# A change to a kernel

A Trainium2 kernel in Tile. Each change is traced through the code before it is run; then its result is given, and at the end why.

## The inputs

From the reference program:

~~~python
D_MODEL = 1024
BATCH = 1
SEQ = 512
DEPTH = 2
N_EVEN = (DEPTH + 1) // 2
N_ODD = DEPTH // 2
EPS = 1e-6
NEG_INF = -1e30
Q_BLOCK = 128
FOX_WIDTH = D_MODEL // 2
FOX_HEAD_DIM = 64
FOX_HEADS = FOX_WIDTH // FOX_HEAD_DIM
SC_WIDTH = D_MODEL - FOX_WIDTH
SC_GROUPS = SC_WIDTH // 64
SC_K = 3
AB_IN = 3 * FOX_WIDTH + FOX_HEADS + 3 * SC_WIDTH
LRU_WIDTH = D_MODEL
LRU_BW = 256
LRU_BLOCKS = LRU_WIDTH // LRU_BW
RG_CONV_K = 4
RG_C = 8.0
RG_MIN_RAD = 0.9
RG_MAX_RAD = 0.999
MEM_LEN = 256
MEM_HEADS = 4
MEM_HEAD_DIM = D_MODEL // MEM_HEADS
D_FF = ((8 * D_MODEL // 3 + 255) // 256) * 256
D_MIX = D_MODEL
POOL_WIDTH = D_MIX // 4
POOL_WINDOWS = (2, 4, 8, 16)
POOL_GROUP_DIM = POOL_WIDTH // len(POOL_WINDOWS)
NSA_WIDTH = D_MIX - POOL_WIDTH
N_Q_HEADS = 8
HEAD_DIM = NSA_WIDTH // N_Q_HEADS
N_KV_GROUPS = 2
HEADS_PER_GROUP = N_Q_HEADS // N_KV_GROUPS
KV_WIDTH = N_KV_GROUPS * HEAD_DIM
N_BRANCHES = 3
CMP_STRIDE = 16
CMP_BLOCK = 2 * CMP_STRIDE
SLC_BLOCK = 64
WINDOW = 512
def setup_inputs(seed=0):
    out = dict(first_inputs(seed))
    for name, value in second_inputs(seed + 1).items():
        if name != "x":
            out[name + "_2"] = value
    return out
def setup_inputs(seed=0):
    import zlib
    import numpy as np
    out = dict(_drawn_inputs(seed))
    spreads = {}
    factors = {'g_mix_post': 2.668,
     'g_cross_pre': 3.039,
     'g_cross_post': 2.722,
     'g_ffn_pre': 2.776,
     'g_ffn_post': 3.911,
     'c_conv_b': 3.164,
     'c_b_a': 39.359,
     'c_b_i': 8.0,
     'pool_scale_2': 22.623,
     'cmp_pos_k_2': 90.331,
     'cmp_k_w1_2': 2.841,
     'cmp_k_w2_2': 2.874,
     'cmp_pos_v_2': 33.072,
     'ln1_b_2': 3.445,
     'b_gate_2': 2.855}
    for name, (base, spread) in spreads.items():
        noise = np.random.default_rng([zlib.crc32(name.encode()), seed]).standard_normal(out[name].shape)
        drawn = base * np.exp(spread * noise) if base else spread * noise
        out[name] = jnp.asarray(drawn.astype(out[name].dtype))
    for name, factor in factors.items():
        out[name] = (out[name] * factor).astype(out[name].dtype)
    return out
~~~

## The kernel

This version passes the check below. Parts that the changes do not touch are left out, as marked.

~~~python
from contextlib import ExitStack
import numpy as np
import concourse.bass as bass
import concourse.tile as tile
from concourse import mybir
from concourse._compat import with_exitstack
F32 = mybir.dt.float32
F32R = mybir.dt.float32r
AF = mybir.ActivationFunctionType
OP = mybir.AluOpType
AX = mybir.AxisListType
P = 128
T = 512
NT = T // P
D = 1024
ND = D // P
DEPTH = 2
MEM = 256
# ... lines 19 to 24 left out
FOXW = 512
HD2 = 96
# ... lines 27 to 29 left out
AHEAD = 4
LOADS = 2
WBUFS = AHEAD + 4
# ... lines 33 to 39 stand in the diff
def _taps(w):
    w = np.asarray(w)
    return w.reshape(w.shape[0], -1, P).transpose(2, 0, 1).reshape(P, -1)
# ... lines 43 to 46 left out
def _params():
# ... lines 48 to 55 left out
        ent.append(((n,), ND, lambda i, n=n: _cols(i[n][0])))
# ... lines 57 to 78 left out
    at, o = {}, 0
    for key, n, _ in ent:
        at[key] = (o, n)
        o += n
    return ent, at, o
def _kt(name, idx, rows, c0, cn):
# ... lines 85 to 90 stand in the diff
def _pack(order, inp):
    out = np.zeros((len(order), P, UNIT), np.float32)
    for u, key in enumerate(order):
        for name, idx, r, rn, c, cn, to_r, to_c in key:
            out[u, to_r:to_r + rn, to_c:to_c + cn] = inp[name][idx][r:r + rn, c:c + cn]
# ... lines 96 to 98 left out
        self.nc, self.pool, self.src, self.order, self.record = nc, pool, src, order, record
        self.loaded, self.split, self.used = 0, 0, 0
        self.stage, self.parts, self.high, self.held = {}, {}, [], set()
        self.behind = lambda: None
# ... lines 103 to 119 left out
            h = pool.tile([P, UNIT], F32R, tag="wh", bufs=WBUFS, name=f"wh{i}")
            l = pool.tile([P, UNIT], F32R, tag="wl", bufs=WBUFS, name=f"wl{i}")
# ... lines 122 to 129 left out
    def boost(self, n=1):
        if not self.record:
            self._low(self.split - 1)
            self._ahead(self.split + n + LOADS, self.split + n)
# ... lines 134 to 136 left out
    def take(self, key, hold=False, ahead=AHEAD):
        i = self.used
        if hold:
            self.held.add(i)
        if self.record:
            self.order.append(key)
            self._ahead(i + 1, i + 1)
        else:
            assert self.order[i] == key, (i, key, self.order[i])
            self._low(i + ahead - 1)
            self._ahead(i + 1 + ahead + LOADS, i + 1 + ahead)
        self._low(i)
        self.used += 1
        self.behind()
        h, l = self.parts.pop(i)
        return (h, l, i) if hold else (h, l)
    def release(self, units):
        self.held -= {u[2] for u in units}
def _run_all(gen):
    try:
        while True:
            next(gen)
    except StopIteration as e:
        return e.value
def _weave(main, fill, rate):
    due = 0.0
    for _ in main:
        due += rate
        while due >= 1.0:
            due -= 1.0
            next(fill, None)
    for _ in fill:
        pass
# ... lines 170 to 174 left out
    def add(self, gen):
        if next(gen, self) is not self:
            self.live.append(gen)
# ... lines 178 to 180 left out
class _Group:
    def __init__(self, core, keysets, rhs, rows, parts):
        self.c, self.rhs, self.rows, self.parts, self.n = core, rhs, rows, parts, len(keysets)
        self.keys = list(zip(*keysets))
        self.at = [(i, j) for i, keys in enumerate(self.keys) for j in range(_width(keys[0]) // P)]
        self.units, self.pss = {}, None
    def step(self, part, k):
        c = self.c
        self.pss = self.pss or [c.ps() for _ in range(self.n)]
        i, j = self.at[k]
        several = len(self.parts) > 1
        if part == 0 and j == 0:
            self.units[i] = [c.W.take(key, True, 0 if several else AHEAD) for key in self.keys[i]]
        (t0, t1), r = self.parts[part], self.rows[k]
        b = [x[:, t0:t1] for x in self.rhs(k)]
        w = slice(P * j, P * j + P)
        for ps, u in zip(self.pss, self.units[i]):
            c.mm3(ps[:, t0:t1], (u[0][:r, w], u[1][:r, w]), b, k == 0, k == len(self.rows) - 1)
        if part == len(self.parts) - 1 and self.at[k + 1:k + 2] != [(i, j + 1)]:
            c.W.release(self.units.pop(i))
# ... lines 201 to 207 stand in the diff
            self.group = _Group(self.c, [self.keys(m) for m in range(self.grouped)], self.rhs, self.rows, ((0, T),))
        self.group.step(0, self.done)
        self.done += 1
    def early(self, chunks, there):
        c, behind = self.c, [None, None]
        for k in chunks + [None, None]:
            while k is not None and not there(k):
                yield "out"
            yield "out"
            last, ready = behind
            if last is not None:
                c.lo(c.hl[:, last], c.y[:, last], c.hh[:, last])
            if k is not None:
                c.hi(c.hh[:, k], c.y[:, k])
            if ready is not None:
                yield "unit"
                self.step()
            behind = [k, last]
    def full(self):
        if self.grouped:
# ... lines 228 to 239 stand in the diff
                at = [(u, slice(P * j, P * j + P)) for u, key in zip(units, self.keys(m)) for j in range(_width(key) // P)]
                for k in range(K):
                    (wh, wl, _), w = at[k]
                    r = self.rows[k]
                    c.mm3(ps[:, t0:t1], (wh[:r, w], wl[:r, w]), [x[:, t0:t1] for x in self.rhs(k)], k == 0, k == K - 1)
# ... lines 245 to 250 left out
    def add(self, m, src, t0, t1):
        c, act = self.c, self.c.nc.scalar.activation
        if self.parts is None:
            self.parts = [c.t("acc", 2), c.t("sq", 2)]
        if m in (0, ND - 1):
            act(self.parts[m > 0][:, t0:t1], src, AF.Square)
            return
        acc, sq = self.parts[0][:, t0:t1], c.t()[:, t0:t1]
        act(sq, src, AF.Square)
        c.nc.gpsimd.tensor_tensor(acc, acc, sq, op=OP.add)
# ... lines 261 to 264 left out
    def tile(self, m, ps, t0, t1):
        c, nc = self.c, self.c.nc
        y, src = c.y[:, m, t0:t1], ps[:, t0:t1]
        if self.summed:
            nc.vector.scalar_tensor_tensor(y, src, 0.5, y, op0=OP.mult, op1=OP.add)
            self.y2.add(m, y, t0, t1)
        else:
            self.y2.add(m, src, t0, t1)
            nc.scalar.activation(y, src, AF.Copy)
    def sums(self, half):
        self.ps = self.c.ps()
# ... lines 276 to 299 left out
        x, hh, hl = c.x[:, k, t0:t1], c.hh[:, k, t0:t1], c.hl[:, k, t0:t1]
# ... lines 301 to 306 left out
class _LayerNorm:
    def __init__(self, core, g, b, scale=None, out=None):
        self.c, self.g, self.b, self.scale, self.out = core, g, b, scale, out
# ... lines 310 to 312 left out
        x, src = c.x[:, m, t0:t1], ps[:, t0:t1]
# ... lines 314 to 320 left out
            mean = c.ps("Y")
# ... lines 322 to 335 left out
        ps = self.ps = c.ps()
# ... lines 337 to 339 left out
        c, nc, ps = self.c, self.c.nc, self.ps
# ... lines 341 to 350 left out
    def steps(self):
        c, nc = self.c, self.c.nc
        rest = None
        for half, (t0, t1) in enumerate(HALVES):
            R, C = self.RC[half][:, :HALF], self.RC[half][:, HALF:]
# ... lines 356 to 377 left out
class _Core:
    def __init__(self, ctx, tc, w, pv, ramp, xT, memT, out, order, record):
# ... lines 380 to 382 left out
        _, at, npv = _params()
        const = ctx.enter_context(tc.tile_pool(name="const", bufs=1))
        main = ctx.enter_context(tc.tile_pool(name="main", bufs=1))
# ... lines 386 to 390 left out
        self.hh = main.tile([P, ND, T], F32R, name="hh")
        self.hl = main.tile([P, ND, T], F32R, name="hl")
        self.y = main.tile([P, ND, T], F32, name="y")
        pvt = const.tile([P, npv], F32, name="pvt")
        self.pv = lambda *key: pvt[:, at[key][0]:at[key][0] + at[key][1]]
        self.memT, self.ramp = memT, ramp
        xv = xT.rearrange("(c p) t -> p c t", p=P)
        self.W = _Weights(nc, wpool, w, order, record)
        self.bg = _Stages()
        self.W.behind = self.bg.tick
# ... lines 401 to 411 left out
        self.ident = self.pv("ident")
# ... lines 413 to 419 left out
    def t(self, tag="t", bufs=5, w=T, dt=F32):
        return self.tmp.tile([P, w], dt, tag=tag, bufs=bufs, name=tag)
    def s(self, w=8):
        return self.tmp.tile([P, 8], F32, tag="s", bufs=24, name="s")[:, :w]
    def ps(self, tag="ps"):
        return self.psum.tile([P, T], F32, tag=tag, bufs=6 if tag == "ps" else 2, name=tag)
    def lo(self, out, src, hi):
        self.nc.vector.tensor_tensor(out, src, hi.bitcast(F32), op=OP.subtract)
    def hi(self, out, src, scale=1.0):
        self.nc.scalar.activation(out, src, AF.Copy, scale=scale)
    def split(self, h, l, src):
        self.hi(h, src)
        self.lo(l, src, h)
    def cut(self, k):
        self.W.boost()
        self.split(self.hh[:, k], self.hl[:, k], self.y[:, k])
    def mm3(self, ps, a, b, start, stop):
        (ah, al), (bh, bl) = a, b
        mm = self.nc.tensor.matmul
        mm(ps, ah, bh, start=start, stop=False)
        mm(ps, ah, bl, start=False, stop=False)
        mm(ps, al, bh, start=False, stop=stop)
    def h(self, k, rows=P, c0=0, c1=T):
        return self.hh[:rows, k, c0:c1], self.hl[:rows, k, c0:c1]
    def lin(self, keys, rhs, rows, M=P, N=T, tag="ps"):
        ps = None
        k, K = 0, len(rows)
        for key in keys:
            yield "unit"
            ps = ps or self.ps(tag)
            wh, wl = self.W.take(key)
            for j in range(_width(key) // P):
                r = rows[k]
                c = slice(P * j, P * j + M)
                self.mm3(ps[:M, :N], (wh[:r, c], wl[:r, c]), rhs(k), k == 0, k == K - 1)
                k += 1
# ... lines 456 to 461 stand in the diff
        self.nc.vector.tensor_tensor(d.rearrange("p (n q) -> p n q", q=P), self.ident[:, None, :].to_broadcast(shape),
                                     col[:, :, None].to_broadcast(shape), op=OP.mult)
        return d
    def spread(self, d):
        ps = self.ps("Y")[:, :d.shape[-1]]
        self.nc.tensor.matmul(ps, self.ones, d, start=True, stop=True)
# ... lines 468 to 470 left out
    def compact(self, ps, accs, n, j0=0):
# ... lines 472 to 481 left out
        ps = self.ps("Y")
# ... lines 483 to 489 left out
        ps = _run_all(products)
        return ps, r, self.spread(d)
    def keep(self, ps, w=T, tag="R", bufs=2):
        r = self.t(tag, bufs)
        self.nc.scalar.activation(r[:, :w], ps[:, :w], AF.Copy)
        return r
    def prenorm(self, g):
        sums = _Squares(self)
        for c in range(ND):
            x = self.x[:, c]
            self.hi(self.hh[:, c], x, g[:, c:c + 1])
            self.nc.vector.scalar_tensor_tensor(self.hl[:, c], x, g[:, c:c + 1], self.hh[:, c].bitcast(F32),
                                                op0=OP.mult, op1=OP.subtract)
            sums.add(c, x, 0, T)
        return sums.parts
    def join(self, products, post, first, hooks={}):
        for m, ps in products.full():
            if m in hooks:
# ... lines 508 to 514 stand in the diff
        def advance(n):
            nonlocal done
            while done < n:
                next(steps)
# ... lines 519 to 534 stand in the diff
            post.spread(1)
# ... lines 536 to 555 stand in the diff
        nc = self.nc
        def hidden(pg, pu, hh, hl, R):
            th, a, b = self.t(), self.t(), self.t()
            g = pg
            if R is not None:
# ... lines 561 to 572 left out
        R = None
        with self.tc.tile_pool(name="ffn", bufs=1) as pool:
# ... lines 575 to 606 left out
TURN, SCORES, VALUES, FILL = 0, 1, 2, 3
HIGH, EXP = 0, 1
MAX, FACTOR, LOW, AFTER = 0, 1, 2, 3
class _Fill:
    def __init__(self, gen):
        self.gen, self.due = gen, 0.0
        self.kind = next(gen, None)
    def step(self):
        self.kind = next(self.gen, None)
    def units(self):
        while self.due >= 1.0 and self.kind == "unit":
            self.due -= 1.0
            self.step()
    def finish(self):
        while self.kind:
            self.step()
def _pipe(jobs, ready=lambda n: None, fills=()):
    live, n = [], 0
    jobs = list(jobs)
    while n < len(jobs) or live:
        work = []
        for fill, due in fills:
# ... lines 629 to 641 left out
        for _, f in sorted(work, key=lambda w: w[0]):
            f()
        n += 1
# ... lines 645 to 651 stand in the diff
        def start():
# ... lines 653 to 658 stand in the diff
            nc.scalar.activation(p, box["s"][:, :n], AF.Exp, bias=m, accum_out=z)
        def factor():
            p = box["p"]
            nc.vector.reciprocal(r, z)
            if gate is not None:
# ... lines 664 to 672 left out
                turned[:] = [self.pool.tile([P, w], F32R, tag=f"pt{x}", name=f"pt{x}") for x in "hl"]
# ... lines 674 to 683 left out
        for _ in range(self.probs - 4):
# ... lines 685 to 691 left out
    def keys(self, turned, k, q0):
        o = self.stride * k
        return [pt[:, o + q0:o + T] for pt in turned]
# ... lines 695 to 706 left out
def fox(c, state):
    nc = c.nc
    name = "ab_w_in"
    with c.tc.tile_pool(name="fox", bufs=1) as pool:
        vh = pool.tile([P, NT, FOXW], F32R, name="vh")
        vl = pool.tile([P, NT, FOXW], F32R, name="vl")
        kz = [[[pool.tile([P, T], F32R, name=f"kz{i}{a}{x}") for x in "hl"] for a in "ab"] for i in range(2)]
# ... lines 714 to 719 left out
        pv = [c.ps() for _ in range(NT)]
        pf = c.ps()
        f0 = 3 * FOXW
        rows = [P] * ND
# ... lines 724 to 737 left out
            ps = c.ps("Y")
# ... lines 739 to 755 left out
            ps = c.ps("Y")
# ... lines 757 to 767 left out
        ps, r, R = c.factor(state, c.lin(c.lin_keys(name, 0, 0), c.h, rows))
        R = c.keep(R)
        Rs = c.t("R", 2)
        nc.scalar.activation(Rs, R, AF.Copy, scale=64 ** -0.5)
# ... lines 772 to 777 left out
        def project(p, ps=None):
# ... lines 779 to 783 left out
            q[p] = [pool.tile([P, T], F32R, tag=f"q{x}", bufs=2, name=f"q{x}") for x in "hl"]
# ... lines 785 to 817 left out
        def filling():
            for p in range(1, 4):
                yield from project(p)
# ... lines 821 to 827 stand in the diff
        at = _Attention(c, pool, 384, NT, 4)
        mv, pt, box = {}, {}, {}
        def moving(h):
            mv[h] = pool.tile([P, T], F32R, tag="mv", bufs=2, name="mv")
            nc.gpsimd.tensor_scalar(mv[h], nmov, c.pv("hm8")[:, h:h + 1], 1.0, op0=OP.mult, op1=OP.mult)
        def job(h, i):
            p, a = divmod(h, 2)
            n = (i + 1) * P
            turned = pt.setdefault(h, [])
            def scores():
                S = c.ps()
                w = slice(i * P, n)
                kh, kl = kz[p % 2][a]
                c.mm3(S[:, :n], (q[p][0][:, w], q[p][1][:, w]), (kh[:, :n], kl[:, :n]), True, False)
                nc.tensor.matmul(S[:, :n], stat[:, w], mv[h][:, :n], start=False, stop=False)
                nc.tensor.matmul(S[:, w], c.identr, c.causal, start=False, stop=True)
                return S
            def values():
                ps = box[h] = c.ps("Y")
# ... lines 847 to 849 left out
            def take():
                half = slice(64 * a, 64 * a + 64)
                nc.scalar.activation(c.y[half, p], box.pop(h)[half], AF.Copy)
                if a == 1:
                    taken.add(p)
            return at.tile(scores, i, n, turned, None, (values, take) if i == NT - 1 else None)
        fill = _Fill(filling())
        jobs = []
# ... lines 858 to 874 left out
        self.h = [pool.tile([P, ND, MEM], F32R, name=f"mem{x}") for x in "hl"]
        src = c.memT.rearrange("(c p) t -> p c t", p=P)
# ... lines 877 to 901 left out
        self.k, self.v, self.raw = {}, {}, {}
# ... lines 903 to 915 left out
        self.raw[h] = [pk]
        pv = []
        for k0 in range(0, ND, 2):
# ... lines 919 to 930 left out
        pk, ts = self.raw[h][0], []
        self.k[h] = [self.pool.tile([P, 2, MEM], F32R, tag=f"k{x}", bufs=2, name=f"k{x}") for x in "hl"]
# ... lines 933 to 942 left out
        pv = self.raw.pop(h)[1]
        self.v[h] = [self.pool.tile([P, 2, MEM], F32R, tag=f"v{x}", bufs=2, name=f"v{x}") for x in "hl"]
# ... lines 945 to 951 left out
def cross(c, l, mem, first, state, pool):
    nc = c.nc
    rows = [P] * ND
# ... lines 955 to 958 left out
            q[h] = [pool.tile([P, 2, T], F32R, tag=f"q{x}", bufs=2, name=f"q{x}") for x in "hl"]
        qh, ql = (x[:, m] for x in q[h])
        t = c.t()
        nc.vector.tensor_tensor(t, ps, Rs, op=OP.mult)
# ... lines 963 to 973 left out
    _, _, R = c.factor(state, between(fill))
    Rs = c.t("R", 2)
    nc.scalar.activation(Rs, R, AF.Copy, scale=1.0 / 16)
    for j, ps in enumerate(first):
        c.bg.add(keep_q(j // 2, j % 2, ps, nc.gpsimd))
        next(fill)
        if j == 1:
# ... lines 981 to 987 stand in the diff
            yield from mem.project(h)
            yield "out"
            c.bg.add(mem.take_k(h))
            c.bg.add(mem.take_v(h))
            done["h"] = h + 1
            if h < 3:
                pss = []
                for m in range(2):
                    pss.append((yield from c.lin(qk(2 * (h + 1) + m), c.h, rows)))
                yield "out"
                for m, ps in enumerate(pss):
                    c.bg.add(keep_q(h + 1, m, ps, nc.vector))
        yield from products.early([0, 1, 2, 3, 4, 5], taken.__contains__)
    at = _Attention(c, pool, T, 2)
    pt, box, taken = {}, {}, set()
    def job(h, i):
        turned = pt.setdefault(h, [])
        def scores():
            S = c.ps()
            w = slice(i * P, i * P + P)
            for m in range(2):
                a = [x[:, m, w] for x in q[h]]
                b = [x[:, m] for x in mem.k[h]]
                c.mm3(S[:, :MEM], a, b, m == 0, m == 1)
            return S
        def values():
            box[h] = [c.ps("Y") for _ in range(2)]
# ... lines 1015 to 1018 left out
        def take():
            for d, ps in enumerate(box.pop(h)):
                nc.scalar.activation(c.y[:, 2 * h + d], ps, AF.Copy)
                taken.add(2 * h + d)
        return at.tile(scores, i, MEM, turned, None, (values, take) if i == NT - 1 else None)
    fill = _Fill(filling())
    jobs = []
# ... lines 1026 to 1032 left out
    fill.due = 2.0
# ... lines 1034 to 1038 left out
def rglru(c, first, state):
    nc = c.nc
    rows = [P] * ND
    with c.tc.tile_pool(name="lru", bufs=1) as pool:
# ... lines 1043 to 1066 left out
                us[b] = [pool.tile([P, 2, T], F32R, tag=f"u{x}", bufs=2, name=f"u{x}") for x in "hl"]
# ... lines 1068 to 1131 left out
        ps, _, R = c.factor(state, c.lin(c.lin_keys("c_w_in", 0, D), c.h, rows))
        R = c.keep(R)
# ... lines 1134 to 1146 left out
        for k in range(4):
            c.cut(k)
            c.bg.tick()
        c.bg.flush()
        for k in range(4, ND):
# ... lines 1152 to 1158 stand in the diff
    rows = [P] * ND
    H = slice(0, HD2)
# ... lines 1161 to 1194 stand in the diff
                ps = pos[H, 16 * half:16 * half + 16, None].to_broadcast([HD2, 16, 31])
                nc.vector.tensor_tensor(t, s, ps, op=OP.add)
                yield
                g = j % 2
                h, lw = (x[H, :, 31 * g:31 * g + 31] for x in ab[half])
                c.hi(h, t)
                yield
                c.lo(lw, t, h)
            def blocks(j0, pos):
                for half in range(2):
                    ab[half] = [cmp.tile([P, 16, 62], F32R, tag=f"b{half}{x}", name=f"b{half}{x}") for x in "hl"]
# ... lines 1206 to 1220 stand in the diff
                nc.vector.scalar_tensor_tensor(s, s, 1.0, x, op0=OP.add, op1=OP.mult)
# ... lines 1222 to 1240 stand in the diff
                    for b in range(4):
                        nc.tensor.matmul(ps[32 * b:32 * b + 32, HD2 * g:HD2 * g + HD2], hg[H, g],
                                         c.pv("cmp_v_w2_2", l)[H], start=True, stop=True)
                yield
                for low in range(2):
                    for g in range(2):
                        for b in range(4):
                            w = c.pv("hm4")[:, b:b + 1]
                            s = ps[:, HD2 * g:HD2 * g + HD2]
                            if low:
                                nc.vector.scalar_tensor_tensor(vc[g][1][:, b], s, w, vc[g][0][:, b].bitcast(F32),
# ... lines 1252 to 1258 stand in the diff
                nc.vector.tensor_tensor(gt, ps[:, 384:408], c.pv("b_gate", l), op=OP.add)
                yield
                c.lo(v[1][:, t], ps[:, :384], v[0][:, t])
                nc.scalar.activation(gt, gt, AF.Tanh, scale=0.5)
                yield
                nc.vector.tensor_scalar(gt, gt, 1.0, 0.5, op0=OP.add, op1=OP.mult)
            def pool_sums(m, ps):
# ... lines 1266 to 1272 left out
                for w, part in ((1, 0), (2, 64)) if m == 0 else ((1, 0), (2, 0), (4, 0), (8, 64)):
                    yield
                    src, dst = z[cur], z[1 - cur]
# ... lines 1276 to 1282 left out
                d = c.t()
                nc.vector.scalar_tensor_tensor(d, win, c.pv("invw")[:, m:m + 1], u, op0=OP.mult, op1=OP.subtract)
                nc.vector.tensor_tensor(d[:, :16], win[:, :16], c.pv("rc16")[:, 16 * m:16 * m + 16], op=OP.mult)
                nc.vector.tensor_tensor(d[:, :16], d[:, :16], u[:, :16], op=OP.subtract)
                yield
                dd = pooled[m] = [cmp.tile([P, T], F32R, tag=f"d{x}", name=f"d{x}") for x in "hl"]
                c.hi(dd[0], d)
                yield
                c.lo(dd[1], d, dd[0])
            pooled = {}
            def pools(m):
                ps = yield from c.lin(c.lin_keys(name, l, m * P), c.h, rows)
                c.bg.add(pool_sums(m, ps))
            def mix(m):
                wh, wl = c.W.take(tuple(("pool_w_2", (l, 2 * m + i), 0, 64, 0, 64, 64 * i, 64 * i) for i in range(2)))
                while m not in pooled:
# ... lines 1299 to 1316 stand in the diff
                                   (name, l, k * P, P, 2176, 24, 0, 384)))
                for t in range(NT):
# ... lines 1319 to 1343 stand in the diff
                    ps = yp[h]
                    w = slice(192 * (br - 1) + HD2 * g, 192 * (br - 1) + HD2 * g + HD2)
                    for k in range(NT):
                        c.mm3(ps[H, k * P:], [x[:, k, w] for x in v], at.keys(turned, k, k * P), b == "s" and k == 0,
# ... lines 1348 to 1375 stand in the diff
                    nc.vector.tensor_tensor(z, z, gates[:, :, 3 * h], op=OP.mult)
# ... lines 1377 to 1390 stand in the diff
                yield [(TURN, turn)]
                yield [(HIGH, lambda: c.hi(pc[0], box["t"])), (LOW, lambda: c.lo(pc[1], box["t"], pc[0]))]
                yield [(VALUES, values)]
            jobs = []
# ... lines 1395 to 1418 stand in the diff
    kinds += [(n, l) for l in range(DEPTH) for n in ("ffn2a", "nsa", "ffn2b")]
    kinds = kinds[:stages]
    def first(i):
# ... lines 1422 to 1424 left out
        lin = c.lin_keys
        if kind == "cross":
            return [lin("w_xq", l, m * P) for m in range(4)]
# ... lines 1428 to 1434 stand in the diff
    state, pss = c.prenorm(pv("g_mix_pre", 0)), None
    pools = ExitStack()
    for i, (kind, l) in enumerate(kinds):
        end = i == len(kinds) - 1
        if kind in ("fox", "rglru"):
            products = fox(c, state) if kind == "fox" else rglru(c, pss, state)
            pool = pools.enter_context(c.tc.tile_pool(name="cross", bufs=1))
            mem = _Memory(c, l, pool)
            post = _Rms(c, pv("g_mix_post", l), pv("g_cross_pre", l))
# ... lines 1444 to 1468 left out
def _build(units, order, record, stages=None):
    import concourse.bacc as _bacc
    nc = _bacc.Bacc("TRN2", target_bir_lowering=False, num_devices=1)
    _, _, npv = _params()
    dram = lambda n, shape, kind="ExternalInput": nc.dram_tensor(n, shape, F32, kind=kind).ap()
    w = dram("w", (units, P, UNIT))
    pv = dram("pv", (P, npv))
# ... lines 1476 to 1483 left out
    ent, at, npv = _params()
    pv = np.zeros((P, npv), np.float32)
# ... lines 1486 to 1492 left out
    order = []
# ... lines 1494 to 1497 left out
~~~

## The check

Each version is built for the chip and then run in the instruction-level simulator with its race detector on. The run must end, and the outputs must be finite and agree with the reference within bounds. A version can fail by a data race, a semaphore race, a deadlock, NaN or inf, wrong values, a read of memory that it has not written, or a refusal by the build. The simulator fills memory that was never written with NaN and refuses most reads of bytes that still belong to an earlier tile. Tile gives a tile its slot at its first write; tiles of one tag take their slots in the order in which the code first writes them, while other ready work may be reordered; a deadlock over slots is found when the kernel is built.

## Change 1, to the kernel above

~~~diff
--- before.py
+++ after.py
@@ -33,7 +33,12 @@
 HALF = T // 2
 HALVES = ((0, HALF), (HALF, T))
 TAIL = 4
+J = dict(pre=(0, 0, 2, 4), post=(0, 1, 0, 5), lead=2, behind=(1, 2, 4), boost=1)
 GROUPED = 2
+PACK = ((0, 0, 96, 0, 0), (1, 64, 32, 0, 96), (1, 0, 64, 1, 0), (2, 0, 64, 1, 64), (2, 64, 32, 2, 96), (3, 0, 96, 2, 0))
+ROWS = [((k * P, P, 0),) for k in range(ND)]
+KV = [1024 + HD2 * s for s in range(4)]
+SW = [c + HD2 * g for c in (1408, 1792) for g in range(2)]
 def _cols(v):
     v = np.asarray(v).reshape(-1)
     return v.reshape(v.size // P, P).T
@@ -85,6 +90,8 @@
     return tuple((name, idx, r, rn, c0, cn, 0, P * j) for j, (r, rn) in enumerate(rows))
 def _full(k0, n, base=0, step=P):
     return [(base + (k0 + j) * step, step) for j in range(n)]
+def _pieces(base, tile):
+    return tuple((base + HD2 * s + f, n, r) for s, f, n, t, r in PACK if t == tile)
 def _width(key):
     w = max(b[7] + b[5] for b in key)
     return w + (-w) % P if w < UNIT else w
@@ -201,7 +208,6 @@
 class _Products:
     def __init__(self, core, keys, rhs, rows, grouped):
         self.c, self.keys, self.rhs, self.rows, self.grouped = core, keys, rhs, rows, grouped
-        self.halved = min(TAIL, WBUFS // len(keys(0)))
         self.done = 0
     def step(self):
         if self.done == 0:
@@ -228,12 +234,12 @@
             while self.done < len(self.rows):
                 self.step()
             yield from enumerate(self.group.pss)
-        for m in range(self.grouped, ND - self.halved):
+        for m in range(self.grouped, ND - TAIL):
             yield m, _run_all(self.c.lin(self.keys(m), self.rhs, self.rows))
     def tail(self):
         c, tiles, K = self.c, {}, len(self.rows)
         for half, (t0, t1) in enumerate(HALVES):
-            for m in range(ND - self.halved, ND):
+            for m in range(ND - TAIL, ND):
                 if half == 0:
                     tiles[m] = c.ps(), [c.W.take(key, True) for key in self.keys(m)]
                 ps, units = tiles[m]
@@ -456,6 +462,9 @@
         return ps
     def lin_keys(self, name, idx, c0, cn=P):
         return [_kt(name, idx, _full(k0, 4), c0, cn) for k0 in (0, 4)]
+    def packed(self, name, idx, cols, tile):
+        return [tuple((name, idx, (k0 + j) * P, P, cols[s] + f, n, 0, P * j + r)
+                      for j in range(4) for s, f, n, t, r in PACK if t == tile) for k0 in (0, 4)]
     def diag(self, col, n):
         d = self.t("diag", 1)[:, :n * P]
         shape = [P, n, P]
@@ -508,7 +517,7 @@
                 hooks[m]()
             post.tile(m, ps, 0, T)
         tail = products.tail()
-        for _ in range(products.halved):
+        for _ in range(TAIL):
             _, m, ps = next(tail)
             post.tile(m, ps, 0, HALF)
         steps, done = post.steps(), 0
@@ -519,16 +528,15 @@
                 self.W.boost()
                 done += 1
         for j, (_, m, ps) in enumerate(tail):
+            advance(J["pre"][j])
             post.tile(m, ps, HALF, T)
-            self.W.boost(2)
+            self.W.boost(J['boost'])
             if j == 0:
                 post.sums(0)
                 post.factors(0)
             elif j == 1:
                 post.spread(0)
-                advance(1)
-            else:
-                advance(2 * j - 1)
+            advance(J["post"][j])
         if first is None:
             post.sums(1)
             post.factors(1)
@@ -536,20 +544,19 @@
             advance(2 * ND + 1)
             return None
         group = _Group(self, first, self.h, [P] * ND, HALVES)
-        behind = {1: post.sums, 2: post.factors, 4: post.spread}
+        behind = dict(zip(J['behind'], (post.sums, post.factors, post.spread)))
         for half in range(2):
             for k in range(ND):
                 n = half * ND + k
-                advance(min(n + 4, ND if n < 5 else 2 * ND + 1))
+                advance(min(n + J['lead'], ND if n <= J['behind'][2] else 2 * ND + 1))
                 group.step(half, k)
                 if half == 0 and k in behind:
                     behind[k](1)
         return group.pss
-    def out(self, name, idx, rows, order, src=None):
-        K = len(order)
-        keys = lambda m: [_kt(name, idx, [rows[k] for k in order[k0:k0 + 4]], m * P, P) for k0 in range(0, K, 4)]
-        src = src or self.h
-        return _Products(self, keys, lambda k: src(order[k], rows[order[k]][1]), [rows[k][1] for k in order], GROUPED)
+    def out(self, name, idx, rows, order):
+        keys = lambda m: [tuple((name, idx, r, n, m * P, P, to, P * j) for j, k in enumerate(order[k0:k0 + 4])
+                                for r, n, to in rows[k]) for k0 in (0, 4)]
+        return _Products(self, keys, lambda k: self.h(order[k]), [P] * ND, GROUPED)
     def ffn_keys(self, l, gate, up, j):
         return [self.lin_keys(name, l, c0 + j * P) for name, c0 in (gate, up)]
     def ffn(self, l, gate, up, down, first, sums, done, post, nxt):
@@ -645,7 +652,7 @@
 class _Attention:
     def __init__(self, core, pool, stride, chunks, probs=5):
         self.c, self.pool, self.stride, self.chunks, self.probs = core, pool, stride, chunks, probs
-    def tile(self, scores, i, n, turned, gate=None, last=None):
+    def tile(self, scores, i, n, turned, gate=None, last=None, aside=lambda: None):
         c, nc = self.c, self.c.nc
         m, z, r = c.s(1), c.s(1), c.s(1)
         box = {}
@@ -653,6 +660,7 @@
             box["s"] = scores()
         def largest():
             nc.vector.tensor_reduce(m, box["s"][:, :n], axis=AX.X, op=OP.max, negate=True)
+            aside()
         def exp():
             p = box["p"] = self.pool.tile([P, n], F32, tag=f"p{n}" if self.chunks == 2 else "p",
                                               bufs=self.probs, name="p")
@@ -821,7 +829,7 @@
                 yield from short(p)
             yield from products.early(order[:-1], taken.__contains__)
         order, taken = [4, 5, 6, 7, 0, 1, 2, 3], {4, 5, 6, 7}
-        products = c.out("ab_w_out", 0, _full(0, ND), order)
+        products = c.out("ab_w_out", 0, ROWS, order)
         _run_all(project(0, ps))
         _run_all(short(0))
         c.bg.flush()
@@ -981,7 +989,7 @@
             c.bg.add(mem.take_k(0))
     _run_all(fill)
     c.bg.add(mem.take_v(0))
-    products = c.out("w_xo", l, _full(0, ND), list(range(ND)))
+    products = c.out("w_xo", l, ROWS, list(range(ND)))
     done = {"h": 1}
     def filling():
         for h in range(1, 4):
@@ -1152,7 +1160,7 @@
             c.W.boost()
             nc.vector.tensor_tensor(c.y[:, k], c.y[:, k], tt[k], op=OP.mult)
             c.split(c.hh[:, k], c.hl[:, k], c.y[:, k])
-    return c.out("c_w_out", 0, _full(0, ND), list(range(ND)))
+    return c.out("c_w_out", 0, ROWS, list(range(ND)))
 def nsa(c, l, first, post, nxt):
     nc = c.nc
     name = "w_in_2"
@@ -1161,34 +1169,49 @@
     scale = HD2 ** -0.5
     with c.tc.tile_pool(name="nsa", bufs=1) as pool:
         pair = lambda shape, n: [pool.tile(shape, F32R, name=f"{n}{x}") for x in "hl"]
-        kk = {b: pair([P, 2, T], f"k{b}") for b in "sw"}
+        ks, kw = pair([P, 2, 32 + T], "ks"), pair([P, 2, T], "kw")
         v = pair([P, NT, 384], "v")
-        kc = pair([P, 2, 32], "kc")
         vc = [pair([P, NT, HD2], f"vc{g}") for g in range(2)]
         gates = pool.tile([P, NT, 24], F32, name="gates")
-        ypool = pool.tile([P, 2, T], F32, name="ypool")
-        col = {"kc": 1024, "vc": 1216, "s": 1408, "w": 1792}
-        hkeys = lambda c0: c.lin_keys(name, l, c0, HD2)
+        hg = [pool.tile([P, 2, 32], F32, name=f"hg{j}") for j in range(2)]
+        for x in hg:
+            nc.gpsimd.memset(x, 0.0)
+        products = c.out("w_out_2", l, [_pieces(256 + 4 * HD2 * g, t) for g in range(2) for t in range(3)]
+                         + [((0, P, 0),), ((P, P, 0),)], [6, 7, 0, 1, 2, 3, 4, 5])
         q = {}
-        def keep(b, g):
-            ps = yield from c.lin(hkeys(col[b] + HD2 * g), c.h, rows)
+        def keep(t, ps=None):
+            if ps is None:
+                ps = yield from c.lin(c.packed(name, l, SW, t), c.h, rows)
+            to = [([x[f:f + n, s % 2, 32:] for x in ks] if s < 2 else [x[f:f + n, s % 2] for x in kw], ps[r:r + n])
+                  for s, f, n, u, r in PACK if u == t]
             def take():
                 yield
-                c.hi(kk[b][0][H, g], ps[H])
-                yield
-                c.lo(kk[b][1][H, g], ps[H], kk[b][0][H, g])
+                for (h, lw), src in to:
+                    c.hi(h, src)
+                yield
+                for (h, lw), src in to:
+                    c.lo(lw, src, h)
             c.bg.add(take())
-        def queries(h):
-            ps = yield from c.lin(hkeys(256 + HD2 * h), c.h, rows, tag="Y")
+        def queries(j):
+            g, t = divmod(j, 3)
+            cols = [256 + HD2 * (4 * g + s) for s in range(4)]
+            ps = yield from c.lin(c.packed(name, l, cols, t), c.h, rows, tag="Y")
             yield "out"
-            q[h] = [pool.tile([P, T], F32R, tag=f"q{x}", bufs=2, name=f"q{x}") for x in "hl"]
-            c.hi(q[h][0][H], ps[H], scale)
-            nc.vector.scalar_tensor_tensor(q[h][1][H], ps[H], scale, q[h][0][H].bitcast(F32),
-                                           op0=OP.mult, op1=OP.subtract)
+            to = []
+            for s, f, n, u, r in PACK:
+                if u == t:
+                    h = 4 * g + s
+                    if h not in q:
+                        q[h] = [pool.tile([P, T], F32R, tag=f"q{x}", bufs=3, name=f"q{x}") for x in "hl"]
+                    to.append(([x[f:f + n] for x in q[h]], ps[r:r + n]))
+            for (h, lw), src in to:
+                c.hi(h, src, scale)
+            for (h, lw), src in to:
+                nc.vector.scalar_tensor_tensor(lw, src, scale, h.bitcast(F32), op0=OP.mult, op1=OP.subtract)
         with c.tc.tile_pool(name="cmp", bufs=1) as cmp:
             raw, ab = c.y, {}
-            for j in range(4):
-                nc.scalar.activation(raw[H, j], first[j][H], AF.Copy)
+            for s, f, n, t, r in PACK:
+                nc.scalar.activation(raw[f:f + n, s], first[t][r:r + n], AF.Copy)
             def block(j, pos, half):
                 t = c.t()[H, :496].rearrange("p (l n) -> p l n", n=31)
                 s = raw[H, j].rearrange("p (n l) -> p l n", l=16)[:, :, half:half + 31]
@@ -1206,15 +1229,17 @@
                     for g in range(2):
                         c.bg.add(block(j0 + g, pos, half))
                         yield
-            def compress(n, then):
-                keys = [_kt(n, l, _full(l0, 4, 0, HD2), 0, HD2) for l0 in range(0, 32, 4)]
-                rhs = lambda i: [x[H, i % 16] for x in ab[i // 16]]
-                ps = yield from c.lin(keys, rhs, [HD2] * 32, M=HD2, N=62)
-                c.bg.add(gelu(ps, then))
-            def gelu(ps, then):
-                x, s, th = ps[H, :62], c.t()[H, :62], c.t()[H, :62]
-                hg = cmp.tile([P, 2, 32], F32, tag="hg", bufs=2, name="hg")
-                nc.vector.memset(hg, 0.0)
+            def compress(n, to, then):
+                ps = c.ps()
+                for l0 in range(0, 32, 4):
+                    yield "unit"
+                    wh, wl = c.W.take(_kt(n, l, _full(l0, 4, 0, HD2), 0, HD2))
+                    for i in range(l0, l0 + 4):
+                        w = slice(P * (i - l0), P * (i - l0) + HD2)
+                        c.mm3(ps[:62, :HD2], [x[H, i % 16] for x in ab[i // 16]], (wh[H, w], wl[H, w]), i == 0, i == 31)
+                c.bg.add(gelu(ps[:62, :HD2], to, then))
+            def gelu(x, to, then):
+                s, th, y = (c.t()[:62, :HD2] for _ in range(3))
                 yield
                 nc.scalar.activation(s, x, AF.Square, scale=GELU_C ** 0.5)
                 yield
@@ -1222,19 +1247,24 @@
                 yield
                 nc.scalar.activation(th, s, AF.Tanh, scale=GELU_S)
                 yield
-                nc.vector.scalar_tensor_tensor(hg[H, :, :31], th.rearrange("p (g n) -> p g n", g=2), 1.0,
-                                               x.rearrange("p (g n) -> p g n", g=2), op0=OP.add, op1=OP.mult)
-                yield
-                yield from then(hg)
+                nc.vector.scalar_tensor_tensor(y, th, 1.0, x, op0=OP.add, op1=OP.mult)
+                yield
+                ps = c.ps()
+                nc.tensor.transpose(ps[H, :62], y, c.ident[:62, :62])
+                yield
+                nc.scalar.activation(to[H, :, :31], ps[H, :62].rearrange("p (g n) -> p g n", g=2), AF.Copy)
+                yield
+                yield from then(to)
             def keys_out(hg):
                 ps = c.ps()
                 nc.tensor.matmul(ps[H, :64], c.pv("cmp_k_w2_2", l)[H], hg[H].rearrange("p g n -> p (g n)"),
                                  start=True, stop=True)
                 yield
                 src = ps[H, :64].rearrange("p (g n) -> p g n", g=2)
-                c.hi(kc[0][H], src, 0.5)
-                yield
-                nc.vector.scalar_tensor_tensor(kc[1][H], src, 0.5, kc[0][H].bitcast(F32), op0=OP.mult, op1=OP.subtract)
+                c.hi(ks[0][H, :, :32], src, 0.5)
+                yield
+                nc.vector.scalar_tensor_tensor(ks[1][H, :, :32], src, 0.5, ks[0][H, :, :32].bitcast(F32),
+                                               op0=OP.mult, op1=OP.subtract)
             def values_out(hg):
                 ps = c.ps()
                 for g in range(2):
@@ -1252,7 +1282,7 @@
                                                                op0=OP.mult, op1=OP.subtract)
                             else:
                                 c.hi(vc[g][0][:, b], s, w)
-                    yield
+                        yield
             def values(t, ps):
                 gt = gates[:, t]
                 c.hi(v[0][:, t], ps[:, :384])
@@ -1299,18 +1329,15 @@
                     c.bg.tick()
                 ps = c.ps()
                 c.mm3(ps, (wh[:, :P], wl[:, :P]), pooled[m], True, True)
-                nc.scalar.activation(ypool[:, m], ps, AF.Copy, scale=c.pv("pool_scale", l)[:, m:m + 1])
-            def one():
-                yield from keep("s", 0)
-                yield from pools(0)
-                yield from keep("w", 0)
-                yield from keep("s", 1)
+                nc.scalar.activation(c.y[:, 6 + m], ps, AF.Copy, scale=c.pv("pool_scale", l)[:, m:m + 1])
             def two():
                 mix(0)
                 yield from pools(1)
-                yield from keep("w", 1)
                 yield from queries(0)
             c.bg.add(blocks(0, c.pv("cmp_pos_k_2", l)))
+            _run_all(keep(0, first[3]))
+            _run_all(keep(1))
+            _run_all(keep(2))
             pv = [c.ps() for _ in range(NT)]
             for k in range(ND):
                 wh, wl = c.W.take(((name, l, k * P, P, 1600, 192, 0, 0), (name, l, k * P, P, 1984, 192, 0, 192),
@@ -1319,25 +1346,40 @@
                     c.mm3(pv[t][:, :408], c.h(k, P, t * P, t * P + P), (wh[:, :408], wl[:, :408]), k == 0, k == ND - 1)
             for t in range(NT):
                 c.bg.add(values(t, pv[t]))
-            _weave(one(), compress("cmp_k_w1_2", keys_out), 1.0)
+            _weave(pools(0), compress("cmp_k_w1_2", hg[0], keys_out), 4.0)
             c.bg.add(blocks(2, c.pv("cmp_pos_v_2", l)))
-            _weave(two(), compress("cmp_v_w1_2", values_out), 1.3)
+            _weave(two(), compress("cmp_v_w1_2", hg[1], values_out), 2.0)
             mix(1)
             c.bg.flush()
         with c.tc.tile_pool(name="attend", bufs=1) as ap:
             at = _Attention(c, ap, 384, NT)
-            pt, yp = {}, {}
+            pt, yp, es, taken = {}, {}, {}, {6, 7}
+            adds = c.pv("cadd").rearrange("p (t n) -> p t n", n=32)
             def job(h, b, i):
                 g = h // 4
                 n = (i + 1) * P
                 br = {"s": 1, "w": 2}[b]
                 turned = pt.setdefault((h, b), [])
+                box = {}
                 def scores():
-                    S = c.ps()
+                    S = box["s"] = c.ps()
                     w = slice(i * P, n)
-                    c.mm3(S[:, :n], [x[H, w] for x in q[h]], [x[H, g, :n] for x in kk[b]], True, False)
+                    qt = [x[H, w] for x in q[h]]
+                    kt, o = ([x[H, g] for x in kw], 0) if b == "w" else ([x[H, g] for x in ks], 32)
+                    if b == "s" and i == 0:
+                        es[h] = ap.tile([P, NT, 32], F32, tag="e", bufs=2, name="e")
+                        c.mm3(S[:, 160:192], [x[H, T - P:] for x in q[h]], [x[:, :32] for x in kt], True, True)
+                    if i == NT - 1:
+                        kt, o = [x[:, o:] for x in kt], 0
+                    c.mm3(S[:, :o + n], qt, [x[:, :o + n] for x in kt], True, False)
+                    S = S[:, o:o + n]
                     nc.tensor.matmul(S[:, w], c.identr, c.causal, start=False, stop=True)
                     return S
+                def aside():
+                    if b == "s" and i < NT - 1:
+                        S = box["s"][:, :320].rearrange("p (t n) -> p t n", n=160)[:, :, :32]
+                        ts = slice(0, NT, NT - 1) if i == 0 else slice(i, i + 1)
+                        nc.vector.tensor_tensor(es[h][:, ts], S if i == 0 else S[:, :1], adds[:, ts], op=OP.add)
                 def values():
                     if b == "s":
                         yp[h] = c.ps("Y")
@@ -1348,28 +1390,27 @@
                               b == "w" and k == NT - 1)
                 def take():
                     if b == "w":
-                        nc.scalar.activation(c.y[H, h], yp[h][H], AF.Copy)
+                        for s, f, m, t, r in PACK:
+                            if s == h % 4:
+                                nc.scalar.activation(c.y[r:r + m, 3 * g + t], yp[h][f:f + m], AF.Copy)
+                        if h % 4:
+                            taken.add(3 * g + h % 4 - 1)
                 gate = gates[:, i, 3 * h + br:3 * h + br + 1]
-                return at.tile(scores, i, n, turned, gate, (values, take) if i == NT - 1 else None)
+                return at.tile(scores, i, n, turned, gate, (values, take) if i == NT - 1 else None, aside)
             def compressed(h):
                 g = h // 4
-                e = ap.tile([P, NT, 32], F32, tag="e", bufs=2, name="e")
-                ef = e.rearrange("p t n -> p (t n)")
                 m, z = c.s(4), c.s(4)
                 bc = lambda x: x[:, :, None].to_broadcast([P, NT, 32])
                 pc = [ap.tile([P, P], F32R, tag=f"pc{x}", bufs=2, name=f"pc{x}") for x in "hl"]
                 box = {}
-                def scores():
-                    S = box["s"] = c.ps()
-                    for i in range(NT):
-                        c.mm3(S[:, 32 * i:32 * i + 32], [x[H, i * P:i * P + P] for x in q[h]],
-                              [x[H, g] for x in kc], True, True)
                 def largest():
-                    nc.vector.tensor_tensor(ef, box["s"][:, :P], c.pv("cadd"), op=OP.add)
+                    e = box["e"] = es[h]
+                    box["f"] = e.rearrange("p t n -> p (t n)")
                     nc.vector.tensor_reduce(m, e, axis=AX.X, op=OP.max)
                     nc.vector.tensor_tensor(e, e, bc(m), op=OP.subtract)
                 def factor():
-                    nc.vector.tensor_tensor(ef, ef, c.pv("cmul"), op=OP.mult)
+                    e = box["e"]
+                    nc.vector.tensor_tensor(box["f"], box["f"], c.pv("cmul"), op=OP.mult)
                     nc.vector.tensor_reduce(z, e, axis=AX.X, op=OP.add)
                     nc.vector.tensor_scalar(z, z, 1e-30, None, op0=OP.max)
                     nc.vector.reciprocal(z, z)
@@ -1377,14 +1418,13 @@
                     nc.vector.tensor_tensor(e, e, bc(z), op=OP.mult)
                 def turn():
                     box["t"] = c.ps()[:, :P]
-                    nc.tensor.transpose(box["t"], ef, c.ident)
+                    nc.tensor.transpose(box["t"], box["f"], c.ident)
                 def values():
                     for i in range(NT):
                         c.mm3(yp[h][H, i * P:i * P + P], [x[:, i] for x in vc[g]], pc, False, False)
-                yield [(SCORES, scores)]
                 yield [(MAX, largest)]
                 yield []
-                yield [(EXP, lambda: nc.scalar.activation(ef, ef, AF.Exp))]
+                yield [(EXP, lambda: nc.scalar.activation(box["f"], box["f"], AF.Exp))]
                 yield []
                 yield [(AFTER, factor)]
                 yield []
@@ -1395,24 +1435,16 @@
             for h in range(8):
                 s, w = ([job(h, b, i) for i in range(NT)] for b in "sw")
                 jobs += s + [compressed(h)] + w + [iter(())]
-            def chain(gens):
-                for g in gens:
-                    yield from g
-            qs = _Fill(chain(queries(h) for h in range(1, 8)))
-            qs.step()
-            _pipe(jobs, fills=[(qs, lambda n: n % 5 == 0)])
+            def filling():
+                for j in range(1, 6):
+                    yield from queries(j)
+                yield from products.early([6, 7, 0, 1, 2, 3, 4], taken.__contains__)
+            qs = _Fill(filling())
+            due = lambda n: n < 60 and n // 10 != 2 and n % 5 == 1 or (0.3 if 60 < n < 78 else 0)
+            _pipe(jobs, fills=[(qs, due)])
+            c.cut(5)
             qs.finish()
-        with c.tc.tile_pool(name="mix", bufs=1) as mix:
-            ph, pl = (mix.tile([P, 2, T], F32R, name=f"p{x}") for x in "hl")
-            for m in range(2):
-                c.split(ph[:, m], pl[:, m], ypool[:, m])
-            for k in range(8):
-                c.W.boost()
-                c.split(c.hh[H, k], c.hl[H, k], c.y[H, k])
-            def src(k, r):
-                return c.h(k, r) if k < 8 else (ph[:, k - 8], pl[:, k - 8])
-            table = [(256 + HD2 * h, HD2) for h in range(8)] + [(0, P), (P, P)]
-            return c.join(c.out("w_out_2", l, table, [8, 9] + list(range(8)), src), post, nxt)
+        return c.join(products, post, nxt)
 def _program(c, stages):
     pv = c.pv
     kinds = [("fox", 0), ("cross", 0), ("ffn1", 0), ("rglru", 1), ("cross", 1), ("ffn1", 1)]
@@ -1428,7 +1460,7 @@
         if kind == "rglru":
             return [lin("c_w_in", 0, m * P) for m in range(4)]
         if kind == "nsa":
-            return [lin("w_in_2", l, c0, HD2) for c0 in (1024, 1120, 1216, 1312)]
+            return [c.packed("w_in_2", l, KV, t) for t in range(3)] + [c.packed("w_in_2", l, SW, 0)]
         gate, up = (("w_ffn_gu", 0), ("w_ffn_gu", DFF)) if kind == "ffn1" else (
             (f"ffn{1 + (kind == 'ffn2b')}_w_{n}_2", 0) for n in ("gate", "up"))
         return [keys for j in range(2) for keys in c.ffn_keys(l, gate, up, j)]
~~~

### Trace

1. Hunks in order.
- Constants `J`, `PACK`, `ROWS`, `KV`, `SW`, `_pieces`.
- `_Products`: `halved` replaced by `TAIL` = 4.
- `packed`: weight keys placing four 96-column blocks in three 128-column tiles.
- `join`: pacing of `advance`, `boost`, `behind`.
- `out`: keys from row pieces, always two units, 128 rows.
- `_Attention.tile`: `aside` hook after the max; fox, cross and rglru pass `ROWS`.
- `nsa`: `ks` [P,2,544], `kw`, `hg` pair cleared by GpSimd; `keep`, `queries` read PSUM by `PACK` pieces; tag `q` bufs 3.
- `compress`: operands swapped, output `ps[:62, :96]`; `gelu` gains a transpose; `keys_out` writes `ks[..., :32]`.
- `mix` writes `c.y[:, 6 + m]`; `keep` calls moved; weave rates.
- `job`: compressed scores folded into `S`, `es[h]` tag `e` bufs 2; `take` writes packed `c.y`.
- `filling`, `due`, `c.cut(5)`; the mix pool goes; `first` returns four packed key sets.

2. Does `PACK` cover everything once? Entries are (s, f, n, t, r). Tile 0: s0 0..96 at 0, s1 64..96 at 96. Tile 1: s1 0..64 at 0, s2 0..64 at 64. Tile 2: s3 0..96 at 0, s2 64..96 at 96. Every tile has 128 rows and every block has 96. Partition accesses are 96 from 0, 64 from 0 or 64, and 32 from 64 or 96. Moves are PSUM 96→SBUF 64, 64→0, and the reverses in `take`. In `c.lo(lw, src, h)` one input is PSUM and one SBUF; the Trainium skill's "VectorE: DVE Perf Modes" says the refusal compares start partitions among SBUF inputs, and there is only one. A rule against a shifted output: the Trainium skill does not say.

3. Columns. `KV` = 1024, 1120, 1216, 1312 equals the old list. `SW` = 1408, 1504, 1792, 1888; s<2 goes to `ks[.., s % 2, 32:]`, s≥2 to `kw`, matching the old `col`. `_width` of a packed key: 384+96+32 = 512 for tile 0, 384+64+64 for tile 1, four k-tiles each. For `w_out_2`, chunk 3g+t takes `_pieces(256 + 384g, t)`, and `take` writes `c.y[r:r + m, 3 * g + t]` from `yp[h][f:f + m]`: the same map. Chunks 6 and 7 are weight rows 0..256, written by `mix` with `pool_scale`.

4. `join` pacing. j=0: advance 0, 0; `sums(0)`, `factors(0)`. j=1: `advance(0)`, `spread(0)`, `advance(1)`. j=2: `advance(2)`, `advance(0)` does nothing. j=3: 4, then 5. No step precedes `spread(0)`. In the group loop n=0..4 gives min(n+2, 8) ≤ 6, and `spread(1)` is issued at k=4. n=5 gives 7, n=7 gives 9, n=15 gives 17. The old lead was n+4; the step-to-chunk maps are in lines 276 to 299 and 356 to 377, left out. The printed tail `advance(2 * ND + 1)` shows 16 chunks and one extra step, so chunk n needs at most n+2 steps, which `lead=2` supplies. Held units in `tail`: 4 tiles × 2 units = 8 = `WBUFS`, equal to the old min(4, 8//2) for eight chunks.

5. Accumulation bits in `S`. For b="s", i=0: the first `mm3` fills columns 160..192 with start and stop. Then `S[:, :160]` starts again. The Trainium skill's "PSUM — Partial Sum Buffer" says a first matmul clears the written-bits of the bank but leaves data readable. Nothing accumulates on 160..192 later, so the values survive; matmuls complete in program order per "TensorE: Matmul & The Clock Gate". The causal matmul adds on columns 32..160, whose bits the second group set. i=1: width 288; i=2: 416; i=3: `o` becomes 0, width 512 against `ks[:, 32:544]`. All fit one bank.

6. `aside`. i=0: view of 320 columns as [2,160], first 32 each: columns 0..32 (query tile 0) and 160..192 (query tile 3), into `es[h][:, 0:4:3]`. Both are written. i=1,2: `S[:, :1]` is columns 0..32 only. All four t of `es[h]` are written before `compressed(h)`, provided job i=2 reaches `largest` first: it starts two positions earlier and has one stage before MAX, while `compressed` has MAX as its first stage. `es[h]` is read inside `largest`, at run time, so the name exists.

7. Unwritten bytes. `ks[H, :, :32]` comes from `keys_out`; column 31 of each group is zero through the `hg` memset, since only `:31` is overwritten. `ks`, `kw`, `q` are read on `H` only. `raw` chunks 0..3 are written on 0..96 and read on `H`. `early` reads full chunks: chunk 0 needs s0 and s1, marked at h%4=1; chunk 1 at 2; chunk 2 at 3. Chunk 5 is cut after the pipe. `hh[:, 6]` is overwritten only after `queries(5)` has been issued, as `filling` is sequential.

8. `compress`. `out = lhsT.T @ rhs` with lhsT [96,62] and rhs [96,96] gives [62,96], the transpose of the old result; the cross terms of `mm3` are the same three. The fp32 transpose gives `ps[H, :62]` with identity [62,62]. `s, th, y` take three of the five `t` slots and are first written in later stages, while `block` and `pool_sums` also draw from that tag; each is released after its own readers.

9. PSUM tag `ps`, 6 slots. Entry holds four `first` tiles; three are released by the `raw` copies, `first[3]` by the `take` stages in `c.bg`. `keep(1)` and `keep(2)` each make two `W.take` calls, each ticking `bg`. `pv` needs four while keep(2)'s tile is live: five. With `first[3]` and keep(1) freed by then this fits; their readers do not depend on PE work after them. In `gelu` the compress tile, and after it the transpose tile, is live beside `lin` tiles, within six.

10. Tag `q`, 3 slots. `queries(0)` opens q0, q1; j=1 opens q2; j=2 opens q3 in q0's slot; j=3 opens q4, q5; j=4 q6; j=5 q7. Each head spans ten positions. `due` is true at n = 1, 6, 11, 16, 31, 36, 41, 46, 51, 56: ten units. With no initial `qs.step()`, j=1 runs at 1 and 6, completing q1 before n=10. j=2 runs at 11 and 16, after head 0's last scores at n=8, before n=20. j=3 runs at 31, 36 and needs q1 and q2 released, last read at n=28: the purpose of `n // 10 != 2`. j=4 at 41, 46 needs q3 (n=38); j=5 at 51, 56 needs q4 (n=48). No slot cycle. `early` gets 0.3 × 17 ≈ 5 units, holding two `ps` tiles beside the score and turn tiles. Chunk 4 is marked when head 6 is taken; `finish` ends the rest. How `_pipe` handles "out" is left out.

11. Tag "Y", 2 slots, shared by `queries` and `yp[h]` as before, with fewer query tiles. SBUF: `ypool`, `kc` and the mix pool go; `q` gains 4 KiB.

12. Weighing. No certain fault appears. The riskiest new access is the `aside` read of columns 160..192 after a second start in the same bank, closed because the bits are cleared, the data stays and nothing accumulates there. Remaining risks are slot pressure on `ps` or `q` and `lead=2`, both resting partly on omitted lines. The version is expected to pass.

Verdict before the run: it passes the check (chance of passing: 66 in 100).

### Result

The version read memory that it had not written, or went out of bounds.

~~~text
RuntimeError: Attempt to read data for sbuf tensor dl_18803 (id: 3263) accessed memory that's potentially conflicting with
  - ptl_2043 (line 681, id: 394)
~~~

## Trying a fix

The message says that a read of `dl_18803` met bytes last owned by `ptl_2043` (line 681, id 394), an earlier attention tile. `dl` is the low half made in `pool_sums`. There `dd = pooled[m] = [...]` publishes the pair, `c.hi(dd[0], d)` fills `dh`, and only one stage later `c.lo(dd[1], d, dd[0])` fills `dl`. `mix` ticks `while m not in pooled`, so a loop that really waits stops right after the high half, and `mm3` reads `dl` unwritten. `_weave(pools(0), ..., 4.0)` set it off: when `pool_sums(0)` is added, one unit of `compress` is left, so few ticks precede `mix(0)`. The repair here is to make the flag mean that both halves are issued. Moving the assignment behind `c.lo` does this for both `m` at any pacing.

~~~diff
--- before.py
+++ after.py
@@ -1316,8 +1316,9 @@
                 nc.vector.tensor_tensor(d[:, :16], d[:, :16], u[:, :16], op=OP.subtract)
                 yield
-                dd = pooled[m] = [cmp.tile([P, T], F32R, tag=f"d{x}", name=f"d{x}") for x in "hl"]
+                dd = [cmp.tile([P, T], F32R, tag=f"d{x}", name=f"d{x}") for x in "hl"]
                 c.hi(dd[0], d)
                 yield
                 c.lo(dd[1], d, dd[0])
+                pooled[m] = dd
             pooled = {}
             def pools(m):
~~~

`mix` now ticks until `c.lo` has been issued, so both operands of its `mm3` are written first. The extra tick also advances `gelu` and `blocks(2, ...)`, which helps the value `compress`: the low half of block `g` = 1 needs two ticks before its first unit is read, and `mix(0)` likely gives at least that. Slots of tags `t` and `ps` shift by a stage, a small risk. Faults later in attention or in the packed output could have been hidden. Chance of passing: 77 in 100.

The patched version passed the check.

The run confirms that `mix` read `pooled[m]` before its low half was issued, and that no further fault fails the check; the patched version was not run on a chip. It does not show which `m` read. The patch cures the fault: `dl` now has its writer first. Nothing of the change is given up; `mix` ticks to one stage later. Keeping two `keep` calls behind `pools(0)` would add ticks, but leave the early flag.

## Why change 1 failed

The rule comes from the check: most reads of bytes that still belong to an earlier tile are refused, this one included, so the writer of `dl` has to be traced before the second matmul of `mm3`.

On the assumption of one stage per tick, since the body of `tick` is not printed, `pool_sums(0)` needs at least three ticks after `c.bg.add` for `hi` and four for `lo`. The passing kernel gave ten: four from two `keep` calls, five from `compress`, one from the take in `mix`. Change 1 leaves two, so the loop has to wait and stops at the flag.

A chip would be harmed too: by this count `m` = 0 is the pair read too early, and the `ah`·`bl` product would use stale SBUF bytes for `c.y[:, 6]`, with an error of unknown size (not run).

The trace in hindsight. No step visited the stages of `pool_sums` or the wait in `mix`; step 8 named `pool_sums` only as a user of tag `t`. Step 1 listed "`keep` calls moved; weave rates", but no later step ran those rates. Step 3 took chunks 6 and 7 as "written by `mix` with `pool_scale`" without checking what `mix` reads. Step 7, "Unwritten bytes", covered `ks`, `kw`, `q`, `raw` and the `early` chunks, and left out `dd`. The unchecked assumption was that unchanged background stages still finish before their readers.

The printed code allowed the count: `self.W.behind = self.bg.tick` ties progress to weight takes, and the diff removes `keep("w", 0)` and `keep("s", 1)` from behind `pools(0)`. Step 9 counted such ticks for PSUM slots only. Step 12 placed the highest risk in the `aside` read, which the patched version keeps and passes with. Its "No certain fault appears" and its expectation of a pass were false, and its list of remaining risks left out the order of background writes and their readers.

To carry over. When a change removes or re-paces work that ticks background generators, recount the ticks between each `c.bg.add` and its reader. Check also that the ready flag the reader polls is set only after every write that the reader needs has been issued, or that ticks or a flush issue the rest before the read.
